# A change to a kernel

A Trainium2 kernel in Tile for eight cores. Each change is traced through the code before it is run; then its result is given, and at the end why.

## The inputs

From the reference program:

~~~python
D_MODEL = 1024
BATCH = 1
SEQ = 1024
DEPTH = 1
GRID_W = 64
CTX_LEN = 256
N_FOURIER_GROUPS = 4
FOURIER_GROUP_W = 128
FOURIER_W = N_FOURIER_GROUPS * FOURIER_GROUP_W
N_HEADS = 8
QK_NOPE = 64
QK_ROPE = 32
HEAD_QK = QK_NOPE + QK_ROPE
V_DIM = 64
Q_LORA = 256
KV_LORA = 128
MLA_W = N_HEADS * V_DIM
N_BRANCH = 2
D_FF = 4 * D_MODEL
D_IN = FOURIER_W + Q_LORA + KV_LORA + QK_ROPE + N_BRANCH * D_MODEL
ROPE_THETA = 10000.0
Q_BLOCK = 128
EPS = 1e-6
kernel_name = "hybrid_fourier_mla_dit_block"
_drawn_inputs = setup_float32
def setup_float32(seed: int = 0) -> dict:
    key = jax.random.key(0)
    ks = jax.random.split(key, 24)
    D, L = D_MODEL, DEPTH
    def w(k, shape, fan_in, mult=1.0):
        return jax.random.normal(k, shape, jnp.float32) * (mult * fan_in ** -0.5)
    def gain(k, shape):
        return 1.0 + 0.05 * jax.random.normal(k, shape, jnp.float32)
    return {
        "x": jax.random.normal(ks[0], (BATCH, SEQ, D), jnp.float32),
        "c": jax.random.normal(ks[1], (BATCH, D), jnp.float32),
        "ctx": jax.random.normal(ks[2], (BATCH, CTX_LEN, D), jnp.float32),
        "c_ctx": jax.random.normal(ks[3], (D,), jnp.float32),
        "ada_w": w(ks[4], (L, D, 6 * D), D, 0.5),
        "ada_b": 0.02 * jax.random.normal(ks[5], (L, 6 * D), jnp.float32),
        "norm1_g": gain(ks[6], (L, D)),
        "norm2_g": gain(ks[7], (L, D)),
        "w_in": w(ks[8], (L, D, D_IN), D),
        "b_gate": 0.02 * jax.random.normal(ks[9], (L, N_BRANCH * D), jnp.float32),
        "w_fourier": w(ks[10], (L, FOURIER_W, D), FOURIER_W),
        "q_norm_g": gain(ks[11], (L, Q_LORA)),
        "w_qb": w(ks[12], (L, Q_LORA, N_HEADS * HEAD_QK), Q_LORA),
        "kv_norm_g": gain(ks[13], (L, KV_LORA)),
        "w_kvb": w(ks[14], (L, KV_LORA, N_HEADS * (QK_NOPE + V_DIM)), KV_LORA),
        "q_gain": gain(ks[15], (L, HEAD_QK)),
        "k_gain": gain(ks[16], (L, HEAD_QK)),
        "w_mla_o": w(ks[17], (L, MLA_W, D), MLA_W),
        "w_out": w(ks[18], (L, D, D), D),
        "w_up": w(ks[19], (L, D, D_FF), D),
        "w_down": w(ks[20], (L, D_FF, D), D_FF),
    }
def setup_float32(seed=0):
    import zlib
    import numpy as np
    out = dict(_drawn_inputs(seed))
    spreads = {}
    factors = {'ctx': 8.0,
     'c_ctx': 6.662,
     'norm1_g': 7.972,
     'b_gate': 23.109,
     'q_norm_g': 8.0,
     'w_qb': 3.945,
     'kv_norm_g': 8.0,
     'q_gain': 8.0,
     'k_gain': 8.0,
     'norm2_g': 4.965}
    for name, (base, spread) in spreads.items():
        noise = np.random.default_rng([zlib.crc32(name.encode()), seed]).standard_normal(out[name].shape)
        drawn = base * np.exp(spread * noise) if base else spread * noise
        out[name] = __import__('jax').numpy.asarray(drawn.astype(out[name].dtype))
    for name, factor in factors.items():
        out[name] = (out[name] * factor).astype(out[name].dtype)
    return out
def setup_inputs():
    return {k: jnp.asarray(v).astype(jnp.bfloat16) for k, v in setup_float32(0).items()}
~~~

## The kernel

This version passes the check below. Parts that the changes do not touch are left out, as marked.

~~~python
import numpy as np
import ml_dtypes
import concourse.bass as bass
from concourse import mybir
BF = mybir.dt.bfloat16
F32 = mybir.dt.float32
F16 = mybir.dt.float16
ACTF = mybir.ActivationFunctionType
ALU = mybir.AluOpType
AX = mybir.AxisListType
CORES = ("core_a", "core_b", "hbm")
KB = 1024
def input_shard_spec():
    return {
        "x": (None, CORES, None),
        "ctx": (None, CORES, None),
        "c": (None, CORES),
        "c_ctx": (CORES,),
        "ada_w": (None, CORES, None),
        "w_qb": (None, None, CORES),
        "w_kvb": (None, None, CORES),
        "w_up": (None, None, CORES),
    }
def rope_tables():
    n = np.arange(1024)
    row, col = (n // 64).astype(np.float32), (n % 64).astype(np.float32)
    freqs = (10000.0 ** (-np.arange(8, dtype=np.float32) / 8)).astype(np.float32)
    ar, ac = row[:, None] * freqs[None], col[:, None] * freqs[None]
    ang = np.concatenate([ar, ar, ac, ac], axis=-1)
    return np.cos(ang).astype(np.float32), np.sin(ang).astype(np.float32)
def constants():
# ... lines 32 to 37 left out
    for i in range(32):
        if i < 16:
            xr[64 + i] = cos[rows, i]
            xr[96 + i] = sin[rows, i] * sgn[i]
        else:
            yc[64 + i] = cos[cols, i]
            yc[96 + i] = sin[cols, i] * sgn[i]
    qtab = np.concatenate([xr, yc], axis=1)
    n = np.arange(1024)
    th = 2 * np.pi * ((n[:, None] * n[None, :]) % 1024) / 1024
    cn, sn = np.cos(th), np.sin(th)
    cs = np.zeros((8, 1024, 256), np.float32)
# ... lines 50 to 52 left out
    m = np.arange(128)
    t2 = 2 * np.pi * ((m[:, None] * m[None, :]) % 128) / 128
    ident = np.eye(128)
    comb = np.zeros((128, 96))
# ... lines 57 to 64 left out
def kernel(tc, ins, outs):
    nc = tc.nc
    ET = mybir.EngineType
    with tc.manual_schedule(engines={ET.PE, ET.Activation, ET.DVE}):
        _block(tc, nc, ins, outs)
def _block(tc, nc, ins, outs):
    G = [list(range(8))]
# ... lines 72 to 76 left out
    PE, ACT, DVE, POOL, SP = nc.tensor, nc.scalar, nc.vector, nc.gpsimd, nc.sync
    SYNC = mybir.DependencyInfo(mybir.DependencyClass.Sync, mybir.DependencyReason.DATA)
    MUL, ADD, MAX, MIN = ALU.mult, ALU.add, ALU.max, ALU.min
# ... lines 80 to 84 left out
    ):
        def at(shape, dt, name, kb):
            return arena.tile(shape, dt, name=name, offset=int(kb * KB))
        def ps(name, tag, dt=F32):
            bufs = {"s": 3, "t": 2, "f": 2, "v": 1}[tag]
            return psp.tile([128, 512 if dt == F32 else 1024], dt, name=name, tag=tag, bufs=bufs)
# ... lines 91 to 109 left out
        CS = at([128, 8, 256], F16, "CS", 104)
        ZT = at([128, 4, 256], F16, "ZT", 108)
# ... lines 112 to 118 left out
        U = [at([128, 512], F16, f"U{i}", 122 + i) for i in range(2)]
# ... lines 120 to 123 left out
        x2a = at([128, 8, 128], BF, "x2a", 130.5)
        gt = [at([128, 4, 128], F32, f"gt{i}", 133 + 2 * i) for i in range(4)]
        uS = [at([128, 8, w], BF, f"uS{i}", kb) for i, (w, kb) in enumerate([(256, 133), (128, 137), (128, 139)])]
        v1 = [at([128, 512], F32, f"v1_{i}", 141 + 2 * i) for i in range(2)]
# ... lines 128 to 148 left out
        mp1a = shp.tile([128, 8, 32], F32, name="mp1a")
        mp2a = shp.tile([128, 8, 32], F32, name="mp2a")
        gatt = shp.tile([128, 8, 64], F16, name="gatt")
        cbh = mp.tile([128, 992], BF, name="cbh")
# ... lines 153 to 155 left out
        csil = mp.tile([128, 2], BF, name="csil")
        vecA = mp.tile([56, 128], BF, name="vecA")
        vecs = mp.tile([97, 128], BF, name="vecs")
        qtab = mp.tile([128, 80], F32, name="qtab")
        ktab = mp.tile([128, 64], F32, name="ktab")
        wq = mp.tile([128, 2, 128], BF, name="wq")
        wkv = mp.tile([128, 128], BF, name="wkv")
        loads = []
        def wload(out, in_, depth=3):
            d = SP.dma_start(out=out, in_=in_)
            if len(loads) >= depth:
                tc.add_manual_dep(d.ins, loads[-depth].ins.name, SYNC, reason="prefetch depth")
            loads.append(d)
            return d
        def rows(src):
            return src.rearrange("(r f) -> r f", f=128)
        def kpn(src):
            return src.rearrange("(k p) n -> p k n", p=128)
# ... lines 174 to 182 left out
        eps = mp.tile([128, 4], F32, name="eps")
# ... lines 184 to 188 left out
        ss1 = mp.tile([128, 2], F32, name="ss1")
        ss2 = mp.tile([128, 3], F32, name="ss2")
        st = mp.tile([128, 224], F16, name="st")
        sc = mp.tile([32, 224], F16, name="sc")
        kT = mp.tile([97, 1280], F16, name="kT")
        qT = mp.tile([97, 1024], F16, name="qT")
        V = mp.tile([128, 10, 65], BF, name="V")
# ... lines 196 to 206 left out
        ) as cc:
            sem = list(cc.sems)
            def gather(dst, src, s, pat="R p f -> S p R f"):
                inc = cc.remote_dma_broadcast_einops(dst, src, remote_sem=sem[s], repeat=pat)
                cc.wait_inc(sem[s], inc, acquire=[dst])
# ... lines 212 to 220 left out
            def load_qkv(i):
                return wload(w_qkv[:, 2 * i : 2 * i + 2, :], win[:, 2 * i : 2 * i + 2, 512:928], depth=9)
# ... lines 223 to 225 left out
            ce = mp.tile([128, 2], F32, name="ce")
            csl = mp.tile([128, 2], F16, name="csl")
            ACT.activation(out=ce[:], in_=csil[:], func=ACTF.Exp, scale=-1.0)
            DVE.tensor_scalar(out=ce[:], in0=ce[:], scalar1=1.0, scalar2=None, op0=ADD)
            DVE.reciprocal(out=ce[:], in_=ce[:])
            DVE.tensor_tensor(out=csl[:], in0=ce[:], in1=csil[:], op=MUL)
            def warm_pe(n, early=False):
                warm = ps("warm", "s")
                for _ in range(n):
                    if early:
                        PE.matmul(warm[:], lhsT=x_sb[:, 0:128], rhs=x_sb[:, 0:512], start=True, stop=True)
                    else:
                        PE.matmul(warm[:, 0:480], lhsT=idh, rhs=chh, start=True, stop=True)
            warm_pe(2, True)
# ... lines 240 to 242 left out
            mp1 = mp.tile([128, 32], F32, name="mp1")
            mp1_w = DVE.tensor_copy(out=mp1[:], in_=mps1[:, 0:32])
            gather(mp1a[:], mp1[:], 0)
            def late_load(out, in_):
                d = POOL.dma_start(out=out, in_=in_)
                tc.add_manual_dep(d.ins, mp1_w.ins.name, SYNC, reason="gather first")
            for i in range(2, 4):
                d = load_qkv(i)
                tc.add_manual_dep(d.ins, mp1_w.ins.name, SYNC, reason="gather first")
# ... lines 252 to 254 left out
            for i in range(4):
                d = wload(w_f[:, 2 * i : 2 * i + 2, :], win[:, 2 * i : 2 * i + 2, 0:512])
                if i == 0:
                    tc.add_manual_dep(d.ins, mp1_w.ins.name, SYNC, reason="gather first")
            SP.dma_start(out=ktab[:], in_=ktab_d[bass.ds(pid * 128, 128), :])
            def load_g(c, i):
                return wload(w_g[c][:, 2 * i : 2 * i + 2, :], win[:, 2 * i : 2 * i + 2, 928 + 512 * c : 1440 + 512 * c])
            for i in range(2):
                load_g(0, i)
            ssc = mp.tile([32, 1], F32, name="ssc")
            def rstd(out, bias, **kw):
                ACT.activation(out=out, in_=out, func=ACTF.Ln, bias=bias)
                ACT.activation(out=out, in_=out, func=ACTF.Exp, scale=-0.5)
# ... lines 268 to 270 left out
            rstd(ssc[:], eps[0:32, 0:1])
            DVE.tensor_scalar(out=xn[:], in0=x_sb[:], scalar1=ss1[:, 0:1], scalar2=None, op0=MUL)
            ACT.activation(out=ctxn[:], in_=ctx_sb[:], func=ACTF.Copy, scale=ssc[:, 0:1])
            warm_pe(2, True)
            vTA = mp.tile([128, 56], F32, name="vTA")
# ... lines 276 to 282 left out
            md1 = mp.tile([128, 32], F32, name="md1")
            DVE.tensor_reduce(out=md1[:], in_=mp1a[:].rearrange("p r j -> p j r"), axis=AX.X, op=ADD)
            m1v = md1[:].rearrange("p (j v) -> p j v", v=2)
            b1 = mp.tile([128, 8, 2], F32, name="b1")
            a1 = mp.tile([128, 8, 2], F32, name="a1")
            DVE.tensor_tensor(out=a1[:], in0=m1v[:, 8:16, :], in1=vTA[:, 8:16].unsqueeze(2).broadcast_to([128, 8, 2]), op=ADD)
            DVE.scalar_tensor_tensor(out=a1[:], in0=a1[:], scalar=1.0, in1=vTA[:, 48:56].unsqueeze(2).broadcast_to([128, 8, 2]), op0=ADD, op1=MUL)
            DVE.tensor_tensor(out=b1[:], in0=m1v[:, 0:8, :], in1=vTA[:, 0:8].unsqueeze(2).broadcast_to([128, 8, 2]), op=ADD)
            for k in range(8):
                src, dst = tps[k % 2][:, 128 * (k // 2) : 128 * (k // 2) + 128], hTs[k % 2][:, k // 2, :]
                if k % 2 == 0:
                    DVE.tensor_scalar(out=dst, in0=src, scalar1=a1[:, k, 0:1], scalar2=b1[:, k, 0:1], op0=MUL, op1=ADD)
                else:
                    ACT.activation(out=dst, in_=src, func=ACTF.Identity, scale=a1[:, k, 0:1], bias=b1[:, k, 0:1])
            tpcs = [ps(f"tp_cn{i}", "s", F16) for i in range(2)]
            pq = ps("pq", "s")
            def pq_mm(k):
                PE.matmul(pq[:, 0:416], lhsT=hTs[k % 2][:, k // 2, :], rhs=w_qkv[:, k, :], start=(k == 0), stop=(k == 7))
# ... lines 301 to 306 left out
            for k in range(8):
                src, dst = tpcs[k % 2][:, 32 * (k // 2) : 32 * (k // 2) + 32], hcs[k % 2][:, k // 2, :]
                if k % 2 == 0:
                    DVE.tensor_scalar(out=dst, in0=src, scalar1=a1[:, k, 1:2], scalar2=b1[:, k, 1:2], op0=MUL, op1=ADD)
                else:
                    ACT.activation(out=dst, in_=src, func=ACTF.Identity, scale=a1[:, k, 1:2], bias=b1[:, k, 1:2])
            kgb = mp.tile([128, 64], F32, name="kgb")
            ktg = mp.tile([128, 64], F32, name="ktg")
# ... lines 315 to 325 left out
            vT = mp.tile([128, 97], F32, name="vT")
# ... lines 327 to 332 left out
            junk = mp.tile([128, 256], BF, name="junk")
# ... lines 334 to 338 left out
            krt = mp.tile([128, 2, 2, 8], F32, name="krt")
            kro = mp.tile([128, 32], F32, name="kro")
# ... lines 341 to 345 left out
            DVE.tensor_copy(out=st[:, 128:160], in_=pq[:, 384:416])
            DVE.tensor_tensor(out=st[:, 192:224], in0=kro[:], in1=krt[:].rearrange("p a h e -> p (a h e)"), op=ADD)
            DVE.tensor_copy(out=sc[:, 128:160], in_=pc[0:32, 128:160])
            DVE.tensor_tensor(out=sc[:, 192:224], in0=pc[0:32, 128:160], in1=kgb[0:32, 0:32], op=MUL)
            DVE.tensor_scalar(out=st[:, 0:128], in0=pq[:, 256:384], scalar1=ss2[:, 1:2], scalar2=None, op0=MUL)
            DVE.tensor_scalar(out=sc[:, 0:128], in0=pc[0:32, 0:128], scalar1=ss2[0:32, 2:3], scalar2=None, op0=MUL)
            warm_pe(4)
            qln = mp.tile([128, 256], F16, name="qln")
            ACT.activation(out=qln[:], in_=pq[:, 0:256], func=ACTF.Copy, scale=ss2[:, 0:1])
            tk = ps("tk", "t", F16)
            PE.transpose(tk[0:96, 160:288], st[:, 128:224], idh)
            PE.transpose(tk[0:96, 288:320], sc[:, 128:224], idh[0:32, 0:32])
            PE.transpose(tk[:, 0:128], st[:, 0:128], idh)
            PE.transpose(tk[:, 128:160], sc[:, 0:128], idh[0:32, 0:32])
            ACT.copy(out=snk[0:96, 160:320], in_=tk[0:96, 160:320])
            snk_w = DVE.tensor_scalar(out=snk[:, 0:160], in0=tk[:, 0:160], scalar1=vT[:, 82:83], scalar2=None, op0=MUL)
            gather(gk, snk[:], 1)
            tq = ps("tq", "v", F16)
            for k in range(2):
                PE.transpose(tq[:, 128 * k : 128 * k + 128], qln[:, 128 * k : 128 * k + 128], idh)
            for k in range(2):
                snq_w = DVE.tensor_scalar(out=snq[:, 128 * k : 128 * k + 128], in0=tq[:, 128 * k : 128 * k + 128], scalar1=vT[:, 80 + k : 81 + k], scalar2=None, op0=MUL)
            gather(gq, snq[:], 2)
            for n in range(2, 8):
                d = load_g(n // 4, n % 4)
                if n < 5:
                    tc.add_manual_dep(d.ins, snq_w.ins.name, SYNC, reason="gather first")
            cs_v = cs_d[bass.ds(pid, 1)].rearrange("o (r p) f -> p (o r) f", p=128)
            for i in range(2):
                wload(CS[:, 4 * i : 4 * i + 4, :], cs_v[:, 4 * i : 4 * i + 4, :])
            for i in range(4):
                load_g(2, i)
            wf_d, wm_d, wo_d = kpn(ins["w_fourier"][0]), kpn(ins["w_mla_o"][0]), kpn(ins["w_out"][0])
            for i in range(4):
                wload(w_fo[:, i : i + 1, :], wf_d[:, i : i + 1, :], depth=4)
            for i in range(4):
                wload(ada2[:, 1024 * i : 1024 * i + 1024], ins["ada_w"][0][:, 2048 + 1024 * i : 3072 + 1024 * i], depth=4)
            for i in range(4):
                load_g(3, i)
            for i in range(4):
                wload(w_mo[:, i : i + 1, :], wm_d[:, i : i + 1, :], depth=4)
            for i in range(8):
                wload(w_out[:, i : i + 1, :], wo_d[:, i : i + 1, :], depth=4)
            pf = ps("pf", "f")
            for k in range(8):
                PE.matmul(pf[:, 0:512], lhsT=hTs[k % 2][:, k // 2, :], rhs=w_f[:, k, :], start=(k == 0), stop=(k == 7))
            ACT.copy(out=snf[:], in_=pf[:, 0:512])
            gather(gf, snf[:], 3)
            xT = mp.tile([128, 8, 128], BF, name="xT")
            tpx = ps("tp_x", "f", BF)
            for k in range(8):
                PE.transpose(tpx[:, 128 * k : 128 * k + 128], x_sb[:, 128 * k : 128 * k + 128], ident)
            warm_pe(1)
            nb = mp.tile([128, 16], F32, name="nb")
            gates = mp.tile([128, 16, 128], BF, name="gates")
            DVE.tensor_scalar(out=nb[:], in0=vT[:, 64:80], scalar1=-1.0, scalar2=None, op0=MUL)
            def gate_units(c, pg, o):
                def unit(j):
                    for k in range(8):
                        PE.matmul(
                            pg[:, o + 128 * j : o + 128 * j + 128],
                            lhsT=w_g[c][:, k, 128 * j : 128 * j + 128],
                            rhs=hTs[k % 2][:, k // 2, :],
                            start=(k == 0),
                            stop=(k == 7),
                        )
                return [lambda j=j: unit(j) for j in range(4)]
            def gate_copy(c, pg, o):
                DVE.tensor_copy(out=gt[c][:], in_=pg[:, o : o + 512].rearrange("p (j t) -> p j t", j=4))
            def gate_exp(c, js, src):
                for j in js:
                    ACT.activation(out=gt[c][:, j, :], in_=src(j), func=ACTF.Exp, scale=-1.0, bias=nb[:, 4 * c + j : 4 * c + j + 1])
                if js[-1] == 3:
                    DVE.tensor_scalar(out=gt[c][:], in0=gt[c][:], scalar1=1e18, scalar2=1.0, op0=MIN, op1=ADD)
            def gate_ln(c):
                ACT.activation(out=gt[c][:], in_=gt[c][:], func=ACTF.Ln)
            def gate_sg(c):
                ACT.activation(out=gates[:, 4 * c : 4 * c + 4, :], in_=gt[c][:], func=ACTF.Exp, scale=-1.0)
            for kk in range(2):
                src = wq[:, kk, 64:96].rearrange(kv4, a=2, h=2)
                dst = wq[:, kk, 96:128].rearrange(kv4, a=2, h=2)
                DVE.tensor_copy(out=dst[:, :, 0, :], in_=src[:, :, 1, :])
                DVE.tensor_copy(out=dst[:, :, 1, :], in_=src[:, :, 0, :])
            DVE.tensor_tensor(out=vT[0:64, 96:97], in0=vT[0:64, 96:97], in1=vT[0:64, 83:84], op=MUL)
            qx = mp.tile([128, 16], F32, name="qx")
            DVE.tensor_scalar(out=qx[:], in0=qtab[:, 0:16], scalar1=vT[:, 96:97], scalar2=1.0 / 16.0, op0=MUL, op1=MUL)
            POOL.tensor_tensor(
                out=table[:],
                in0=qx[:].unsqueeze(2).broadcast_to([128, 16, 64]),
                in1=qtab[:, 16:80].unsqueeze(1).broadcast_to([128, 16, 64]),
                op=MUL,
            )
            tabf = table[:].rearrange("p a b -> p (a b)")
            kvc = mp.tile([128, 256], F16, name="kvc")
            def k_views(ch):
                if ch < 2:
                    r0 = 4 * ch
                    return 512, 4, gk[:, r0 : r0 + 4, 0:128], gk[64:96, r0 : r0 + 4, 160:288], gk[0:32, r0 : r0 + 4, 160:288]
                return 256, 8, gk[:, :, 128:160], gk[64:96, :, 288:320], gk[0:32, :, 288:320]
            kw, ks = [], []
            sqs = sqT + [mp.tile([128, 256], BF, name="sqT2")]
            lnk = lnT + [v1[0]]
            rsk = rsT + [v1[1]]
            sqq = [mp.tile([128, 512], BF, name="sqq0"), sqT[0]]
            def k_mm(ch):
                n, r, kvv, krr, krw = k_views(ch)
                w = ps(f"kw{ch}", "s")
                kw.append(w)
                PE.matmul(w[0:64, 0:n], lhsT=wkv[:, 0:64], rhs=kvv, start=True, stop=True)
                PE.matmul(w[64:96, 0:n], lhsT=idh[64:96, 64:96], rhs=krr, start=True, stop=True, tile_position=(64, 64))
                DVE.tensor_tensor(out=sqs[ch][64:96, 0:n].rearrange("p (r t) -> p r t", r=r), in0=krw, in1=krw, op=MUL)
                if ch == 0:
                    k_sq(0)
                elif ch == 1:
                    DVE.tensor_copy(out=sqs[1][0:64, 0:n], in_=w[0:64, 0:n])
                    DVE.tensor_tensor(out=sqs[1][0:64, 0:n], in0=sqs[1][0:64, 0:n], in1=sqs[1][0:64, 0:n], op=MUL)
            def k_sq(ch):
                n = k_views(ch)[0]
                ACT.activation(out=sqs[ch][0:64, 0:n], in_=kw[ch][0:64, 0:n], func=ACTF.Square)
            def k_ss(ch):
                n = k_views(ch)[0]
                ks.append(ps(f"ks{ch}", "t") if ch < 2 else kw[ch])
                o = 0 if ch < 2 else 256
                ks[ch] = ks[ch][0:96, o : o + n]
                PE.matmul(ks[ch], lhsT=ones[0:96, 0:96], rhs=sqs[ch][0:96, 0:n], start=True, stop=True)
            def k_ln(ch):
                n = k_views(ch)[0]
                ACT.activation(out=lnk[ch][0:96, 0:n], in_=ks[ch], func=ACTF.Ln, bias=eps[0:96, 1:2])
            def k_rs(ch):
                n = k_views(ch)[0]
                ACT.activation(out=rsk[ch][0:96, 0:n], in_=lnk[ch][0:96, 0:n], func=ACTF.Exp, scale=-0.5, bias=eps[0:96, 2:3])
            def k_fin(ch):
                n = k_views(ch)[0]
                DVE.tensor_tensor(out=kT[0:96, 512 * ch : 512 * ch + n], in0=kw[ch][0:96, 0:n], in1=rsk[ch][0:96, 0:n], op=MUL)
            def v_mm(h):
                pv_ = ps(f"pv_{h}", "v")
                for i in range(5):
                    kt = 5 * h + i
                    lhs = gk[:, kt, 0:128] if kt < 8 else kvc[:, 128 * (kt - 8) : 128 * (kt - 8) + 128]
                    PE.matmul(pv_[:, 64 * i : 64 * i + 64], lhsT=lhs, rhs=wkv[:, 64:128], start=True, stop=True)
                ACT.copy(out=V[:, 5 * h : 5 * h + 5, 0:64], in_=pv_[:, 0:320].rearrange("p (k d) -> p k d", k=5))
            qw, qs, pu = [], [], []
            def q_mm(ch):
                w = ps("qw0", "v") if ch == 0 else qw1t
                qw.append(w)
                for kk in range(2):
                    PE.matmul(w[:, 0:512], lhsT=wq[:, kk, :], rhs=gq[:, 4 * ch : 4 * ch + 4, 128 * kk : 128 * kk + 128], start=(kk == 0), stop=(kk == 1))
            def q_sq(ch):
                ACT.activation(out=sqq[ch][0:96, :], in_=qw[ch][0:96, 0:512], func=ACTF.Square)
            def q_ss(ch):
                qs.append(ps(f"qs{ch}", "t")[:])
                PE.matmul(qs[ch], lhsT=ones[0:96, :], rhs=sqq[ch][0:96, :], start=True, stop=True)
            def q_ln(ch):
                ACT.activation(out=lnQ[ch][:], in_=qs[ch], func=ACTF.Ln, bias=eps[:, 1:2])
            def q_rs(ch):
                ACT.activation(out=rsQ[ch][:], in_=lnQ[ch][:], func=ACTF.Exp, scale=-0.5, bias=eps[:, 3:4])
            def q_tab(ch):
                DVE.tensor_tensor(out=U[ch][:], in0=qw[ch][:, 0:512], in1=tabf[:, 512 * ch : 512 * ch + 512], op=MUL)
            def q_pu(ch):
                pu.append(ps(f"pu{ch}", "tv"[ch]))
                PE.matmul(pu[ch][0:96, :], lhsT=comb, rhs=U[ch][:], start=True, stop=True)
            def q_fin(ch):
                DVE.tensor_tensor(out=qT[0:96, 512 * ch : 512 * ch + 512], in0=pu[ch][0:96, :], in1=rsQ[ch][0:96, :], op=MUL)
            fy = mp.tile([128, 4, 128], F16, name="fy")
            mf = mp.tile([128, 8, 128], BF, name="mf")
            def dft_unit(pz, h, g):
                gg = 2 * h + g
                for r in range(8):
                    PE.matmul(pz[:, 256 * g : 256 * g + 256], lhsT=gf[:, r, 128 * gg : 128 * gg + 128], rhs=CS[:, r, :], start=(r == 0), stop=(r == 7))
            def dft_out(pz, h):
                DVE.tensor_copy(out=ZT[:, 2 * h : 2 * h + 2, :], in_=pz[:].rearrange("p (g t) -> p g t", g=2))
            def dft2(tag):
                py = ps("py", tag)
                for g in range(4):
                    PE.matmul(py[:, 128 * g : 128 * g + 128], lhsT=C128, rhs=ZT[:, g, 0:128], start=True, stop=False)
                    PE.matmul(py[:, 128 * g : 128 * g + 128], lhsT=nS128, rhs=ZT[:, g, 128:256], start=False, stop=True)
                return py
            def dft2_out(py):
                ACT.activation(out=fy[:], in_=py[:, 0:512].rearrange("p (g t) -> p g t", g=4), func=ACTF.Copy, scale=float((1024 * 128) ** -0.5))
# ... lines 525 to 553 left out
            atts = mp.tile([128, 8, 64], F16, name="atts")
            mx, mb, pvs = {}, {}, {}
            def sc_ctx(pair):
                c = ps(f"scx{pair}", "s")
                m = mx[pair]
                for i in range(2):
                    qt = 2 * pair + i
                    PE.matmul(c[:, 256 * i : 256 * i + 256], lhsT=qT[0:96, 128 * qt : 128 * qt + 128], rhs=kT[0:96, 1024:1280], start=True, stop=True)
                DVE.tensor_reduce(out=m[:, :, 2], in_=c[:].rearrange("p (i k) -> p i k", i=2), axis=AX.X, op=MAX)
            def sc_x(pair, i, h):
                qt = 2 * pair + i
                t = ps(f"sc{qt}_{h}", "s")
                PE.matmul(t[:], lhsT=qT[0:96, 128 * qt : 128 * qt + 128], rhs=kT[0:96, 512 * h : 512 * h + 512], start=True, stop=True)
                DVE.tensor_reduce(out=mx[pair][:, i, h : h + 1], in_=t[:], axis=AX.X, op=MAX)
            def sc_max(pair):
                b = mb[pair] = mp.tile([128, 2], BF, name=f"mb{pair}", tag="mb", bufs=2)
                DVE.tensor_reduce(out=b[:], in_=mx[pair][:], axis=AX.X, op=MAX)
            def sc_part(pair, n):
                if n == 0:
                    mx[pair] = mp.tile([128, 2, 3], F32, name=f"mx{pair}", tag="mx", bufs=2)
                if n == 4:
                    sc_ctx(pair)
                    sc_max(pair)
                else:
                    sc_x(pair, n % 2, n // 2)
            def maxrow(pair):
                pr = ps(f"pr{pair}", "s")
                for i in range(2):
                    PE.matmul(pr[96:97, 128 * i : 128 * i + 128], lhsT=mb[pair][:, i : i + 1], rhs=nident, start=True, stop=True)
                ACT.copy(out=qT[96:97, 256 * pair : 256 * pair + 256], in_=pr[96:97, 0:256])
            def st_exp(n):
                pair, kk = n // 5, n % 5
                t = ps(f"st{pair}_{kk}", "t")
                for i in range(2):
                    kt = 2 * kk + i
                    PE.matmul(t[:, 256 * i : 256 * i + 256], lhsT=kT[0:97, 128 * kt : 128 * kt + 128], rhs=qT[0:97, 256 * pair : 256 * pair + 256], start=True, stop=True)
                ACT.activation(out=Pb[n % 4][:], in_=t[:], func=ACTF.Exp)
            def pv_mm(n):
                pair, kk = n // 5, n % 5
                if kk == 0:
                    pvs[pair] = ps(f"pv{pair}", "v")
                for i in range(2):
                    for j in range(2):
                        PE.matmul(
                            pvs[pair][:, 65 * j : 65 * j + 65],
                            lhsT=Pb[n % 4][:, 256 * i + 128 * j : 256 * i + 128 * j + 128],
                            rhs=V[:, 2 * kk + i, :],
                            start=(kk == 0 and i == 0 and j == 0),
                            stop=(kk == 4 and i == 1 and j == 1),
                            skip_group_check=True,
                        )
            def normalise(pair):
                pvc = mp.tile([128, 2, 65], F32, name=f"pvc{pair}", tag="pvc", bufs=2)
                ACT.copy(out=pvc[:], in_=pvs[pair][:, 0:130].rearrange("p (j d) -> p j d", j=2))
                rec = mp.tile([128, 2], F32, name=f"rec{pair}", tag="rec", bufs=2)
                DVE.reciprocal(out=rec[:], in_=pvc[:, :, 64])
                bank["att"] = DVE.tensor_tensor(out=atts[:, 2 * pair : 2 * pair + 2, :], in0=pvc[:, :, 0:64], in1=rec[:].unsqueeze(2).broadcast_to([128, 2, 64]), op=MUL)
            mp2 = mp.tile([128, 32], F32, name="mp2")
            bank = {}
            def mod2_mm():
                bank["m2"] = ps("mps2", "f")
                for j in range(32):
                    PE.matmul(bank["m2"][:, j : j + 1], lhsT=ada2[:, 128 * j : 128 * j + 128], rhs=csl[:, 0:1], start=True, stop=True)
            def mod2_out():
                DVE.tensor_copy(out=mp2[:], in_=bank["m2"][:, 0:32])
                gather(mp2a[:], mp2[:], 4)
            def g_unit(c, j):
                if j % 2 == 0:
                    bank[c, j // 2] = ps(f"pg{c}_{j // 2}", "f")
                for k in range(8):
                    PE.matmul(
                        bank[c, j // 2][:, 128 * (j % 2) : 128 * (j % 2) + 128],
                        lhsT=w_g[c][:, k, 128 * j : 128 * j + 128],
                        rhs=hTs[k % 2][:, k // 2, :],
                        start=(k == 0),
                        stop=(k == 7),
                    )
            def g_exp(c, h):
                gate_exp(c, (2 * h, 2 * h + 1), lambda j: bank[c, h][:, 128 * (j % 2) : 128 * (j % 2) + 128])
            def z_unit(h, g):
                if g == 0:
                    bank["z", h] = ps(f"pz{h}", "f")
                dft_unit(bank["z", h], h, g)
            def py_unit():
                bank["y"] = dft2("f")
            def pfo_unit(h, half):
                if half == 0:
                    bank["fo", h] = ps(f"pfo{h}", "f")
                for j in (2 * half, 2 * half + 1):
                    for g in range(4):
                        PE.matmul(bank["fo", h][:, 128 * j : 128 * j + 128], lhsT=w_fo[:, g, 512 * h + 128 * j : 512 * h + 128 * j + 128], rhs=fy[:, g, :], start=(g == 0), stop=(g == 3))
            def mf_out(h):
                DVE.tensor_tensor(out=mf[:, 4 * h : 4 * h + 4, :], in0=bank["fo", h][:].rearrange("p (j t) -> p j t", j=4), in1=gates[:, 4 * h : 4 * h + 4, :], op=MUL)
            def g_fill(c):
                f = [(lambda j=j: g_unit(c, j), [lambda j=j: g_exp(c, j // 2)] if j % 2 else []) for j in range(4)]
                f[3] = f[3] + ([None, lambda: gate_ln(c), lambda: gate_sg(c)] if c < 3 else [],)
                return f
            def z_fill(h):
                return [(lambda: z_unit(h, 0), []), (lambda: z_unit(h, 1), [lambda: dft_out(bank["z", h], h)])]
            fill = g_fill(1) + z_fill(0) + z_fill(1)
            fill += [(mod2_mm, [mod2_out])] + g_fill(2)[0:2] + [(py_unit, [lambda: dft2_out(bank["y"])])] + g_fill(2)[2:4]
            fill += g_fill(3)
            for h in range(2):
                fill += [(lambda h=h: pfo_unit(h, 0), []), (lambda h=h: pfo_unit(h, 1), [lambda h=h: mf_out(h)])]
            posts = []
            drains = []
            def fill_drain():
                while drains:
                    drains.pop(0)()
            def fill_pe(n):
                for _ in range(n):
                    fill_drain()
                    if fill:
                        f, d, *p = fill.pop(0)
                        f()
                        drains.extend(d)
                        if p:
                            posts.extend(p[0])
            def fill_post():
                if posts:
                    p = posts.pop(0)
                    if p is not None:
                        p()
            def g0_exp(*js):
                gate_exp(0, js, lambda j: pg0[:, 128 * j : 128 * j + 128])
            sc_part(0, 0)
            k_ss(2)
            k_ln(2)
            k_rs(2)
            k_fin(1)
            g0u[3]()
            sc_part(0, 1)
            k_fin(2)
            q_sq(1)
            fill_pe(1)
            sc_part(0, 2)
            q_ss(1)
            q_ln(1)
            q_rs(1)
            sc_part(0, 3)
            sc_part(0, 4)
            v_mm(0)
            fill_pe(1)
            maxrow(0)
            v_mm(1)
            sc_part(1, 0)
            st_exp(0)
            sc_part(1, 1)
            g0_exp(0, 1)
            st_exp(1)
            fill_drain()
            q_pu(1)
            sc_part(1, 2)
            q_fin(1)
            g0_exp(2, 3)
            sc_part(1, 3)
            sc_part(1, 4)
            fill_pe(1)
            posts.extend([lambda: gate_ln(0), lambda: gate_sg(0)])
            def pv_step(n):
                pv_mm(n)
                if n % 5 == 4:
                    normalise(n // 5)
            def g3_posts():
                gate_ln(3)
                gate_sg(3)
            for n in range(20):
                if n == 14:
                    md2 = mp.tile([128, 32], F32, name="md2")
                    DVE.tensor_reduce(out=md2[:], in_=mp2a[:].rearrange("p r j -> p j r"), axis=AX.X, op=ADD)
                    DVE.tensor_tensor(out=md2[:], in0=md2[:], in1=vTA[:, 16:48], op=ADD)
                    g1, b2, g2 = md2[:, 0:8], md2[:, 8:16], md2[:, 24:32]
                    a2 = mp.tile([128, 8], F32, name="a2")
                    DVE.scalar_tensor_tensor(out=a2[:], in0=md2[:, 16:24], scalar=1.0, in1=vT[:, 0:8], op0=ADD, op1=MUL)
                    b2h = mp.tile([128, 8], BF, name="b2h")
                    DVE.tensor_copy(out=b2h[:], in_=b2)
                    for j in range(8):
                        DVE.tensor_scalar(out=dg[:, j, :], in0=idh, scalar1=g2[:, j : j + 1], scalar2=None, op0=MUL)
                pair, kk = n // 5, n % 5
                if n + 2 < 20:
                    st_exp(n + 2)
                if pair + 2 < 4:
                    sc_part(pair + 2, kk)
                if kk == 1 and pair < 3:
                    maxrow(pair + 1)
                fill_pe(1)
                if n > 0:
                    pv_step(n - 1)
                    fill_post()
            pv_step(19)
            g3_posts()
            inc = cc.remote_dma_broadcast_einops(gatt[:], atts[:], remote_sem=sem[5], rearrange="R p S f -> S p R f")
            cc.wait_inc(sem[5], inc, acquire=[gatt[:]])
            while fill or posts or drains:
                fill_pe(1)
                fill_post()
                fill_post()
            for i in range(4):
                wload(w_up[:, 2 * i : 2 * i + 2, :], wu_d[:, 2 * i : 2 * i + 2, :])
            def load_dn(n):
                q, i = n // 8, n % 8
                return wload(w_dn[q][:, 4 * i : 4 * i + 4, :], wd_d[:, 4 * i : 4 * i + 4, 256 * q : 256 * q + 256])
            for n in range(10):
                d = load_dn(n)
                if 4 <= n < 7:
                    tc.add_manual_dep(d.ins, bank["att"].ins.name, SYNC, reason="exchange first")
            warm_pe(3)
            for h in range(2):
                gp = ps(f"gp{h}", "s")
                for j in range(4):
                    PE.matmul(gp[:, 128 * j : 128 * j + 128], lhsT=ones, rhs=dg[:, 4 * h + j, :], start=True, stop=True)
                ACT.copy(out=g2r[:, 512 * h : 512 * h + 512], in_=gp[:])
            bup = ps("bup", "f")
            for f in range(4):
                for k in range(8):
                    PE.matmul(bup[:, f : f + 1], lhsT=w_up[:, k, 128 * f : 128 * f + 128], rhs=b2h[:, k : k + 1], start=(k == 0), stop=(k == 7))
            bu = mp.tile([128, 4], F32, name="bu")
            DVE.tensor_copy(out=bu[:], in_=bup[:, 0:4])
            warm_pe(2)
            ta = ps("ta", "t", F16)
            attv = gatt[:].rearrange("p h d -> p (h d)")
            for g in range(4):
                PE.transpose(ta[:, 128 * g : 128 * g + 128], attv[:, 128 * g : 128 * g + 128], idh)
            DVE.tensor_copy(out=attT[:], in_=ta[:, 0:512].rearrange("p (g t) -> p g t", g=4))
            for h in range(4):
                pao = ps(f"pao{h}", "tf"[h // 2])
                sl = slice(2 * h, 2 * h + 2)
                for j in (2 * h, 2 * h + 1):
                    for g in range(4):
                        PE.matmul(pao[:, 128 * (j % 2) : 128 * (j % 2) + 128], lhsT=w_mo[:, g, 128 * j : 128 * j + 128], rhs=attT[:, g, :], start=(g == 0), stop=(g == 3))
                DVE.tensor_tensor(out=ya[:, sl, :], in0=pao[:, 0:256].rearrange("p (j t) -> p j t", j=2), in1=gates[:, 8 + 2 * h : 10 + 2 * h, :], op=MUL)
                DVE.tensor_tensor(out=yT[:, sl, :], in0=ya[:, sl, :], in1=mf[:, sl, :], op=ADD)
            pxt = [ps(f"px{i}", "sssv"[i]) for i in range(4)]
            def wo_mm(j, k):
                PE.matmul(
                    pxt[j // 2][:, 128 * (j % 2) : 128 * (j % 2) + 128],
                    lhsT=w_out[:, k, 128 * j : 128 * j + 128],
                    rhs=yT[:, k, :],
                    start=(k == 0 and j % 2 == 0),
                    stop=(k == 7 and j % 2 == 1),
                    skip_group_check=True,
                )
            for k in range(4):
                for j in range(4):
                    wo_mm(j, k)
            for jp in range(4):
                for k in range(0 if jp > 1 else 4, 8):
                    for j in (2 * jp, 2 * jp + 1):
                        wo_mm(j, k)
                for j in (2 * jp, 2 * jp + 1):
                    DVE.scalar_tensor_tensor(out=x2T[:, j, :], in0=pxt[jp][:, 128 * (j % 2) : 128 * (j % 2) + 128], scalar=g1[:, j : j + 1], in1=xT[:, j, :], op0=MUL, op1=ADD)
                    xa = ACT.activation(out=x2a[:, j, :], in_=x2T[:, j, :], func=ACTF.Copy, scale=a2[:, j : j + 1])
                    if j < 2:
                        gather(xh[j], x2a[:, j, :], 12 + j)
                if jp:
                    gather(xh[1 + jp], x2a[:, 2 * jp : 2 * jp + 2, :].rearrange("p j t -> p (j t)"), 13 + jp)
            for n in range(10, 32):
                d = load_dn(n)
                if n < 13:
                    tc.add_manual_dep(d.ins, xa.ins.name, SYNC, reason="gathers first")
            for jp in range(4):
                ACT.activation(out=x2s[:, 2 * jp : 2 * jp + 2, :], in_=x2T[:, 2 * jp : 2 * jp + 2, :], func=ACTF.Square)
            def up_mm(t, f, h, k):
                v = xh[k] if k < 2 else xh[1 + k // 2]
                o = 0 if k < 2 else 128 * (k % 2)
                PE.matmul(t[:], lhsT=w_up[:, k, 128 * f : 128 * f + 128], rhs=v[:, 4 * h : 4 * h + 4, o : o + 128], start=(k == 0), stop=(k == 7))
            def up_out(n, t, f, h):
                rt, rl = rts[n % 2], rls[n % 2]
                rl3 = rl[:].rearrange("p (r t) -> p r t", r=4)
                dst = uS[max(f - 1, 0)][:, 4 * h : 4 * h + 4, 128 * (f == 1) : 128 * (f == 1) + 128]
                DVE.tensor_tensor(out=rt[:], in0=t[:], in1=rsa[:, 512 * h : 512 * h + 512], op=MUL)
                ACT.activation(out=rl[:], in_=rt[:], func=ACTF.Relu, bias=bu[:, f : f + 1])
                return lambda: DVE.tensor_tensor(out=dst, in0=rl3, in1=rl3, op=MUL)
            def u_send(i):
                inc = cc.remote_dma_broadcast_einops(uv[i], uS[i][:], remote_sem=sem[18 + i], rearrange="R p S f -> S p R f")
                cc.wait_inc(sem[18 + i], inc, acquire=[uv[i]])
            grp = [(f, h) for f in range(2) for h in range(2)]
            pup = [ps(f"pup{i}", "ttfs"[i]) for i in range(4)]
            for k in range(8):
                for i, (f, h) in enumerate(grp):
                    up_mm(pup[i], f, h, k)
                if k == 0:
                    x2p = ps("x2p", "f", BF)
                if k < 2:
                    for j in range(4 * k, 4 * k + 4):
                        PE.transpose(x2p[:, 128 * j : 128 * j + 128], x2T[:, j, :], ident)
                if k == 1:
                    DVE.tensor_copy(out=x2r[:], in_=x2p[:])
                if k == 4:
                    pss = ps("pss", "s")
                    for j in range(8):
                        PE.matmul(pss[:, 0:128], lhsT=ones, rhs=x2s[:, j, :], start=(j == 0), stop=(j == 7))
                    ACT.activation(out=rs2[:], in_=pss[:, 0:128], func=ACTF.Ln, scale=1.0 / 1024.0, bias=eps[:, 0:1])
                    ACT.activation(out=rs2[:], in_=rs2[:], func=ACTF.Exp, scale=-0.5)
                    gather(rsa[:].rearrange("p (r t) -> p r t", r=8), rs2[:], 17)
            late = []
            for n in range(4, 8):
                f, h = n // 2, n % 2
                t = ps(f"pup{n}", "svfs"[n - 4])
                for k in range(8):
                    up_mm(t, f, h, k)
                late.append(t)
            sq = None
            for n in range(8):
                f, h = n // 2, n % 2
                nsq = up_out(n, (pup + late)[n], f, h)
                if sq is not None:
                    sq()
                sq = nsq
                if n in (3, 5, 7):
                    sq()
                    sq = None
                    u_send((n - 3) // 2)
            out_v = outs[0][0].rearrange("(r p) d -> p r d", p=128)
            def u_chunk(k):
                r, i = k // 4, k % 4
                return uv[max(i - 1, 0)][:, r, 128 * (i == 1) : 128 * (i == 1) + 128]
            kparts = [[4 * r + i for r in range(8) for i in p] for p in ((0, 1), (2,), (3,))]
            def down(t, q, part, lo=0, n=256):
                kp = kparts[part]
                for a, k in enumerate(kp):
                    PE.matmul(
                        t[:, 0:n],
                        lhsT=u_chunk(k),
                        rhs=w_dn[q][:, k, lo : lo + n],
                        start=(part == 0 and a == 0),
                        stop=(part == 2 and a == len(kp) - 1),
                    )
            def emit(i, t, q, lo=0, n=256):
                c = 256 * q + lo
                tm, os_ = tms[i % 2], oss[q][:, lo : lo + n]
                DVE.tensor_tensor(out=tm[:, 0:n], in0=t[:, 0:n], in1=g2r[:, c : c + n], op=MUL)
                DVE.tensor_tensor(out=os_, in0=tm[:, 0:n], in1=x2r[:, c : c + n], op=ADD)
                gather(og[q][:, :, lo : lo + n], os_, 6 + i)
            def store(q):
                SP.dma_start(out=out_v[:, :, 256 * q : 256 * q + 256], in_=og[q])
# ... lines 890 to 905 left out
~~~

## The check

Each version is built for the chip and then run in the instruction-level simulator with its race detector on. The run must end, and the outputs must be finite and agree with the reference within bounds. A version can fail by a data race, a semaphore race, a deadlock, NaN or inf, wrong values, a read of memory that it has not written, or a refusal by the build. The simulator fills memory that was never written with NaN and refuses most reads of bytes that still belong to an earlier tile. Tile gives a tile its slot at its first write; tiles of one tag take their slots in the order in which the code first writes them, while other ready work may be reordered; a deadlock over slots is found when the kernel is built. The race detector takes semaphore waits and drains, with what follows from them, as order. Queue order serves between TensorE's matmuls and transposes, except in the row-tile case below; on another engine it does not order a compute instruction's write after an earlier compute instruction's read, whatever the distance. It also counts as data races, when nothing orders them, two engines on one PSUM bank and 32-partition quadrant, reads included; two matmuls from different row tiles of one tiling mode into one bank and quadrant; and two Pool instructions in which different Q7 cores both read or both write the same 16 partitions, the cores being counted from each operand's start partition. A wait on an engine's compute instruction covers its earlier compute instructions. Most reads of SBUF or PSUM bytes last written under another tensor's name are refused, padding included.

## Change 1, to the kernel above

~~~diff
--- before.py
+++ after.py
@@ -415,8 +415,8 @@
             def gate_exp(c, js, src):
                 for j in js:
                     ACT.activation(out=gt[c][:, j, :], in_=src(j), func=ACTF.Exp, scale=-1.0, bias=nb[:, 4 * c + j : 4 * c + j + 1])
-                if js[-1] == 3:
-                    DVE.tensor_scalar(out=gt[c][:], in0=gt[c][:], scalar1=1e18, scalar2=1.0, op0=MIN, op1=ADD)
+            def gate_add(c):
+                DVE.tensor_scalar(out=gt[c][:], in0=gt[c][:], scalar1=1e18, scalar2=1.0, op0=MIN, op1=ADD)
             def gate_ln(c):
                 ACT.activation(out=gt[c][:], in_=gt[c][:], func=ACTF.Ln)
             def gate_sg(c):
@@ -619,7 +619,7 @@
                 gather(mp2a[:], mp2[:], 4)
             def g_unit(c, j):
                 if j % 2 == 0:
-                    bank[c, j // 2] = ps(f"pg{c}_{j // 2}", "f")
+                    bank[c, j // 2] = ps(f"pg{c}_{j // 2}", "t" if (c, j) == (1, 0) else "f")
                 for k in range(8):
                     PE.matmul(
                         bank[c, j // 2][:, 128 * (j % 2) : 128 * (j % 2) + 128],
@@ -646,7 +646,7 @@
                 DVE.tensor_tensor(out=mf[:, 4 * h : 4 * h + 4, :], in0=bank["fo", h][:].rearrange("p (j t) -> p j t", j=4), in1=gates[:, 4 * h : 4 * h + 4, :], op=MUL)
             def g_fill(c):
                 f = [(lambda j=j: g_unit(c, j), [lambda j=j: g_exp(c, j // 2)] if j % 2 else []) for j in range(4)]
-                f[3] = f[3] + ([None, lambda: gate_ln(c), lambda: gate_sg(c)] if c < 3 else [],)
+                f[3] = f[3] + ([lambda: gate_add(c), lambda: gate_ln(c), lambda: gate_sg(c)] if c < 3 else [lambda: gate_add(c)],)
                 return f
             def z_fill(h):
                 return [(lambda: z_unit(h, 0), []), (lambda: z_unit(h, 1), [lambda: dft_out(bank["z", h], h)])]
@@ -683,17 +683,18 @@
             k_fin(1)
             g0u[3]()
             sc_part(0, 1)
+            fill_pe(2)
             k_fin(2)
             q_sq(1)
-            fill_pe(1)
             sc_part(0, 2)
             q_ss(1)
             q_ln(1)
             q_rs(1)
             sc_part(0, 3)
+            fill_drain()
             sc_part(0, 4)
             v_mm(0)
-            fill_pe(1)
+            fill_pe(2)
             maxrow(0)
             v_mm(1)
             sc_part(1, 0)
@@ -708,8 +709,7 @@
             g0_exp(2, 3)
             sc_part(1, 3)
             sc_part(1, 4)
-            fill_pe(1)
-            posts.extend([lambda: gate_ln(0), lambda: gate_sg(0)])
+            posts.extend([lambda: gate_add(0), lambda: gate_ln(0), lambda: gate_sg(0)])
             def pv_step(n):
                 pv_mm(n)
                 if n % 5 == 4:
@@ -753,9 +753,9 @@
             def load_dn(n):
                 q, i = n // 8, n % 8
                 return wload(w_dn[q][:, 4 * i : 4 * i + 4, :], wd_d[:, 4 * i : 4 * i + 4, 256 * q : 256 * q + 256])
-            for n in range(10):
+            for n in range(13):
                 d = load_dn(n)
-                if 4 <= n < 7:
+                if 5 <= n < 8:
                     tc.add_manual_dep(d.ins, bank["att"].ins.name, SYNC, reason="exchange first")
             warm_pe(3)
             for h in range(2):
@@ -807,9 +807,9 @@
                         gather(xh[j], x2a[:, j, :], 12 + j)
                 if jp:
                     gather(xh[1 + jp], x2a[:, 2 * jp : 2 * jp + 2, :].rearrange("p j t -> p (j t)"), 13 + jp)
-            for n in range(10, 32):
+            for n in range(13, 32):
                 d = load_dn(n)
-                if n < 13:
+                if n < 16:
                     tc.add_manual_dep(d.ins, xa.ins.name, SYNC, reason="gathers first")
             for jp in range(4):
                 ACT.activation(out=x2s[:, 2 * jp : 2 * jp + 2, :], in_=x2T[:, 2 * jp : 2 * jp + 2, :], func=ACTF.Square)
~~~

### Trace

1. The diff, hunk by hunk.
   - `gate_exp` loses its `if js[-1] == 3` DVE op. A new `gate_add(c)` does min/add over all of `gt[c][:]`, [128, 4, 128] F32.
   - `g_unit`: the PSUM tile `pg1_0` moves from tag "f" (2 bufs) to tag "t" (2 bufs).
   - `g_fill`: the post list `[None, gate_ln, gate_sg]` becomes `[gate_add, gate_ln, gate_sg]`. For c = 3, `[]` becomes `[gate_add]`.
   - Prologue: `fill_pe(2)` before `k_fin(2)`; the old `fill_pe(1)` after `q_sq(1)` goes; a `fill_drain()` is added before `sc_part(0, 4)`; `fill_pe(2)` follows `v_mm(0)`.
   - The last prologue `fill_pe(1)` goes, and the posts for gate 0 gain `gate_add(0)`.
   - `load_dn`: 13 early loads instead of 10, with the manual dependency on n = 5..7 and then on 13..15.

2. Tag "t" in the prologue. `sc_part(0, 0)` reads `qT[0:96, 0:128]`, so `q_fin(0)` is already written in the code, and with it the readers of `qs0` and `pu0`. `k_rs(1)` must likewise precede `k_fin(1)`, so the reader of `ks1` precedes too. `pg1_0` is first written in `fill_pe(2)`, then `qs1` in `q_ss(1)`, then `st0_0` in `st_exp(0)`.
   Question: does `st0_0` wait for a reader placed after it? `pg1_0` is read by `g_exp(1, 0)`, placed by the new `fill_drain()` before `sc_part(0, 4)`. `qs1` is read by `q_ln(1)`. Both precede `st_exp(0)`, so no cycle forms.

3. Tag "f". `pg1_1` is now first written in `fill_pe(2)` after `v_mm(0)`. The allocations of `pg0` and `qw1t` are left out. In the earlier version `pg1_0` took an "f" slot after `q_sq(1)` while `pg0` still awaited `g0_exp`. `pg1_1` now takes the next "f" slot, also after `q_sq(1)`, with `pg0` in the same state. The number of "f" tiles before it is the same, so the same slot serves. Its reader `g_exp(1, 1)` is drained by `fill_drain()` after `st_exp(1)`. `pz0` comes at n = 0, after that and after `g0_exp(2, 3)`.

4. The fill list has 22 entries: g1 ×4, z ×4, mod2, g2[0], g2[1], py, g2[2], g2[3], g3 ×4, pfo ×4. The prologue takes g1[0], g1[1] in the first `fill_pe(2)` and g1[2], g1[3] in the second. The loop therefore takes:
   n = 0..3: z units; 4: mod2; 5: g2[0]; 6: g2[1]; 7: py; 8: g2[2]; 9: g2[3]; 10..13: g3[0..3]; 14..17: pfo.

5. The posts. The second `fill_pe(2)` takes g1[3] and appends [add1, ln1, sg1]. After `sc_part(1, 4)`, [add0, ln0, sg0] is appended. Six posts stand before the loop. `fill_post()` runs once per trip for n > 0, so n = 1..6 pop add1, ln1, sg1, add0, ln0, sg0. At n = 7 and n = 8 the list is empty.

6. Gates 1 and 0. `gate_add(1)` at n = 1 follows `g_exp(1, 0)` and `g_exp(1, 1)`, both drained in the prologue. `gate_add(0)` at n = 4 follows `g0_exp(0, 1)` and `g0_exp(2, 3)`. Both read a fully written `gt`. These two are sound.

7. Gate 2, at n = 9. Question: is `gt[2][:, 2:4, :]` written when `gate_add(2)` is traced? `fill_pe(1)` does, in order: `fill_drain()` (the drain list of g2[2] is `[]`, since j = 2 is even); `f()`, which is `g_unit(2, 3)`; `drains.extend(d)`, which stores `g_exp(2, 1)`; `posts.extend(p[0])`, which stores [add2, ln2, sg2]. Then, in the same trip, `pv_step(8)` and `fill_post()`. The list was empty, so it pops add2 at once.
   `g_exp(2, 1)`, which writes j = 2 and 3, is only called by `fill_drain()` at n = 10.
   So `DVE.tensor_scalar(out=gt[c][:], in0=gt[c][:], ...)` reads all four j blocks while only j = 0 and 1 have been written, by `g_exp(2, 0)` at n = 7.

8. Could another line write the second half earlier? The printed writers of `gt[2]` are `gate_exp`, `gate_add`, `gate_ln`, and the function `gate_copy`, whose only possible callers lie in left-out lines. Apart from `gate_add(2)` and `gate_ln(2)`, which read them first, `g_exp(2, 1)` is the sole writer of j = 2, 3 in the printed schedule. `gt[2]` sits at arena offset 137 KB, bytes 137 to 139 KB; `uS[1]` is also at 137 KB but is written later. If an earlier tile used those bytes, they still carry its name; if none did, they hold the simulator's NaN fill. Either way the read is of data not written under `gt2`. The old `None` entry supplied exactly the one trip of delay that is now missing.

9. Could scheduling repair this? DVE and ACT are under `manual_schedule`, so the traced order stands. Dependencies are also taken in traced order: add2 has no producer for j = 2, 3, and `g_exp(2, 1)` on ACT comes after it as a write behind a DVE access. No order can place the exponentials first.

10. What would follow if the read were let through. At n = 10 `g_exp(2, 1)` overwrites j = 2, 3 with exp(-z). Then ln2 pops at n = 10 and sg2 at n = 11, giving exp(-ln(exp(-z))) = exp(z) where 1/(1 + exp(-z)) is wanted. Gate rows 10 and 11 feed `ya` for h = 1. This is a finite wrong value, but it comes after the read.

11. Gate 3. At n = 12 the posts are empty (add2 9, ln2 10, sg2 11). At n = 13 g3[3] appends [add3], and the same trip pops it; `g_exp(3, 1)` is drained only at n = 14. The same fault repeats on `gt[3][:, 2:4, :]`.

12. `mf_out(0)` is drained at n = 16 and reads gates 0..3, written by sg0 at n = 6. `mf_out(1)` at n = 18 reads gates 4..7, written by sg1 at n = 3. Both are ready.

13. Loads 10..12 now precede the attention-output work. They write `w_dn[1]` chunks whose placement is left out. They remain ordinary SP loads, tracked by Tile, with `wload`'s depth dependency pointing backwards. The manual dependency points at the earlier `bank["att"]` or `xa`. No forward wait is printed, and the overlay cannot be judged.

14. Weighing. The PSUM tag move closes on `g_exp(1, 0)` being drained before `st_exp(0)`. The fault in step 7 is certain and is met first: `gate_add(2)` reads the unwritten half of `gt[2]` at n = 9. Gate 3 repeats it, and the wrong sigmoid comes later. If the bytes were never touched, the same read might be reported as NaN; the cause remains an unwritten read. The forecast is a read of unwritten or foreign data.

Verdict before the run: it reads memory that it has not written, or goes out of bounds (chance of passing: 4 in 100).

### Result

The version read memory that it had not written, or went out of bounds.

~~~text
concourse.bass_interp.WorkerFailure: Worker process crashed during simulation: 1 (exit code 1), 2 (exit code 1), 3 (exit code 1), 4 (exit code 1), 5 (exit code 1), 6 (exit code 1), 8 (exit code 1)
Worker 1 raised RuntimeError: Attempt to read data for sbuf tensor gt2_155 (id: 53) accessed memory that's potentially conflicting with
- lnQ1_139 (line 87, id: 37)
(The other workers' errors are in this exception's `raised`, and on stderr.)
~~~

## Trying a fix

Step 7 found it: `gate_add(2)` at n = 9 reads all of `gt2` before `g_exp(2, 1)` writes half. The message's `gt2_155`, id 53, is that operand; `lnQ1_139`, id 37, holds the unwritten bytes. Both post lists in `g_fill` need the leading `None`, gate 3's included.

~~~diff
--- before.py
+++ after.py
@@ -647,5 +647,5 @@
             def g_fill(c):
                 f = [(lambda j=j: g_unit(c, j), [lambda j=j: g_exp(c, j // 2)] if j % 2 else []) for j in range(4)]
-                f[3] = f[3] + ([lambda: gate_add(c), lambda: gate_ln(c), lambda: gate_sg(c)] if c < 3 else [lambda: gate_add(c)],)
+                f[3] = f[3] + ([None, lambda: gate_add(c), lambda: gate_ln(c), lambda: gate_sg(c)] if c < 3 else [None, lambda: gate_add(c)],)
                 return f
             def z_fill(h):
~~~

`None` pops at n = 9 and 13; at n = 10 and 14 the drain writes the second half before the add. Seven early posts end at n = 7, so sg1 comes at n = 4 and sg0 at n = 7, before `mf_out(0)` at n = 16. Gate 3's add precedes `g3_posts`. Loads 10 to 12 extend `w_dn[1]`, already first written by load 8. An overlay in left-out lines remains the main risk, a small one. Chance of passing: 92 in 100.

The patched version passed the check.

The run confirms the cure: with the leading `None`, each delayed add comes after the drain that writes the second half. The patched version was not run on a chip. Gate 1 did not need the delay, since its exponentials are drained in the prologue; its posts and gate 0's each come one trip later. Queuing `gate_add(c)` in the drain list of j = 3, behind `g_exp`, is another place to mend, provided that a `None` stays in front of `gate_ln(c)` in the posts; otherwise `gate_ln(2)` would pop at n = 9, before that drain. This form was not run.

## Why change 1 failed

The deciding rule comes from the check's text: most reads of bytes last written under another tensor's name are refused. Before the change, the min/add ran inside `gate_exp`, after the exponentials with `js[-1] == 3`.

A chip would be harmed too (not run). The late exponentials overwrite the added values, `gate_ln(2)` and `gate_sg(2)` then give exp(z) instead of a sigmoid, and gate rows 10 and 11 are wrong.

The trace in hindsight. Step 7 decided it, on the recounts in steps 4 and 5, which hold.

The result settles step 8's doubt: the stale bytes carried another tensor's name rather than the NaN fill.

Step 11's second fault holds on the code, though the failing run stopped before showing it. The patched version does not have it, because of the second `None`.

Steps 2 and 3 lean on left-out lines for `ks1`, `pg0` and `qw1t`. The patched version keeps the PSUM tag move of `pg1_0` and passed. It also keeps the three earlier loads that step 13 could not judge.

To carry over. When an operation over a whole tile is moved out of the call that writes its last part and into a delayed queue, run both queues by hand, including trips where the queue is empty. Check that the last part's writer is issued before the moved operation.
